# A change to a kernel

A Trainium2 kernel in raw Bass. Each change is traced through the code before it is run; then its result is given, and at the end why.

## The inputs

From the reference program:

~~~python
D_MODEL = 1024
BATCH = 1
SEQ = 256
DEPTH = 1
CHUNK = 64
Q_BLOCK = 2 * CHUNK
HEAD_DIM = 64
CONV_CH = 256
CONV_W = 3
SB_HEADS = 6
FOX_HEADS = 6
SB_DIM = SB_HEADS * HEAD_DIM
FOX_DIM = FOX_HEADS * HEAD_DIM
D_MIX = CONV_CH + SB_DIM + FOX_DIM
D_IN = 3 * CONV_CH + 3 * SB_DIM + 3 * FOX_DIM + FOX_HEADS
N_MOD = 6
N_EXPERTS = 32
TOP_K = 4
D_EXPERT = D_MODEL
SWIGLU_ALPHA = 1.702
SWIGLU_LIMIT = 7.0
EPS = 1e-6
DEPTH_2 = 2
CTX_LEN = 256
GRID_W = 64
NA_HEADS = 6
NA_WIN_ROWS = 8
NA_WIN_COLS = 16
GLA_HEADS = 4
GLA_DK = 32
GLA_DV = 64
GLA_RANK = 16
GLA_GATE_NORM = 16.0
GLA_CHUNK = 64
GQA_Q_HEADS = 6
GQA_KV_HEADS = 2
GQA_REP = GQA_Q_HEADS // GQA_KV_HEADS
Q_BLOCK_2 = 128
ROPE_THETA = 10000.0
ROPE_AXIS_PAIRS = HEAD_DIM // 4
FFN_HIDDEN = ((8 * D_MODEL + 3 * 256 - 1) // (3 * 256)) * 256
NA_W = NA_HEADS * HEAD_DIM
GLA_KW = GLA_HEADS * GLA_DK
GLA_VW = GLA_HEADS * GLA_DV
GQA_QW = GQA_Q_HEADS * HEAD_DIM
GQA_KVW = GQA_KV_HEADS * HEAD_DIM
LN_EPS = 1e-5
def setup_inputs(seed=0):
    out = dict(first_inputs(seed))
    for name, value in second_inputs(seed + 1).items():
        if name != "x":
            out[name + "_2"] = value
    return out
def setup_inputs(seed=0):
    import zlib
    import numpy as np
    out = dict(_drawn_inputs(seed))
    spreads = {}
    factors = {'sb_q_g': 5.863,
     'sb_k_g': 6.691,
     'fox_q_g': 6.221,
     'fox_k_g': 4.97,
     'router_b': 3.468,
     'b_mlp1': 8.0,
     'b_mlp2': 8.0,
     'ctx_2': 4.228,
     'b_ada_2': 5.556,
     'na_rpb_2': 64.0,
     'gla_wa2_2': 6.472,
     'gla_ba_2': 45.082,
     'gla_norm_w_2': 8.0,
     'gqa_qnorm_w_2': 8.0,
     'gqa_knorm_w_2': 8.0}
    for name, (base, spread) in spreads.items():
        noise = np.random.default_rng([zlib.crc32(name.encode()), seed]).standard_normal(out[name].shape)
        drawn = base * np.exp(spread * noise) if base else spread * noise
        out[name] = jnp.asarray(drawn.astype(out[name].dtype))
    for name, factor in factors.items():
        out[name] = (out[name] * factor).astype(out[name].dtype)
    return out
~~~

## The kernel

This version passes the check below. Parts that the changes do not touch are left out, as marked.

~~~python
from contextlib import ExitStack, contextmanager
import numpy as np
import concourse.bass as bass
from concourse import mybir
F32 = mybir.dt.float32
F32R = mybir.dt.float32r
U32 = mybir.dt.uint32
I32 = mybir.dt.int32
ALU = mybir.AluOpType
ACT = mybir.ActivationFunctionType
AX_X = mybir.AxisListType.X
P = 128
D = 1024
KC = D // P
S = 256
HD = 64
# ... lines 17 to 23 left out
GH, GDK, GDV = 4, 32, 64
# ... lines 25 to 30 left out
LEVELS = (128, 64, 32, 16, 8, 4, 2, 1)
COARSE = LEVELS[0:3]
EPS_RMS = 1e-6
# ... lines 34 to 38 left out
MOE_SLOTS, SHARED, RINGED = 6, 2, 2
EARLY = [j for j in range(MOE_SLOTS) if not SHARED <= j < SHARED + RINGED]
# ... lines 41 to 46 left out
NAQ, NAK, NAV, GLV, GAQ, GAK, GAV, TOKW = 0, 384, 768, 1152, 1408, 1792, 1920, 2048
SPAN = 2 * CW
# ... lines 49 to 54 left out
def shape_tables():
# ... lines 56 to 81 left out
    lo = np.clip(c - 8, 0, 48)
# ... lines 83 to 104 left out
    at, where = 0, {}
# ... lines 106 to 151 left out
        self.sem, self.base, self.count = sem, 0, 0
    def one(self):
        self.count += 1
        return 1
    def at(self, n):
        return self.base + n
class Builder:
    def __init__(self, nc, dram, where):
        self.nc, self.dram, self.where = nc, dram, where
        self.ctx = ExitStack()
        self.counters = []
        self.names = {}
    def sb(self, name, shape, dt=F32, ctx=None, side="left"):
        self.names[name] = self.names.get(name, 0) + 1
        if self.names[name] > 1:
            name += f"_{self.names[name]}"
        return (ctx or self.ctx).enter_context(self.nc.sbuf_tensor(name, shape, dt, side=side))
    def counter(self, name):
        s = Counter(self.ctx.enter_context(self.nc.semaphore(name)))
        self.counters.append(s)
        return s
# ... lines 173 to 178 left out
    def vec(self, name):
        at, n = self.where[name]
        return self.vecs[:, at:at + n]
    def tab(self, name):
        at, n = self.twhere[name]
        return self.tables[:, at:at + n]
    def allocate(self):
        nc = self.nc
        self.banks = self.ctx.enter_context(nc.psum_tensor("banks", [P, 8, 512], F32))
        self.bank = [self.banks[:, i, :] for i in range(8)]
# ... lines 189 to 192 left out
        self.sums_ready = self.counter("sums_ready")
        self.hi_ready = self.counter("hi_ready")
        self.lo_ready = self.counter("lo_ready")
        self.xhi_ready = self.counter("xhi_ready")
        self.xlo_ready = self.counter("xlo_ready")
        self.sums_taken = self.counter("sums_taken")
        self.pe_ready = self.counter("pe_ready")
        self.dve_ready = self.counter("dve_ready")
        self.act_ready = self.counter("act_ready")
        self.pool_ready = self.counter("pool_ready")
        self.dve_step = self.counter("dve_step")
        self.act_step = self.counter("act_step")
# ... lines 205 to 242 left out
        self.res_ready = self.counter("res_ready")
        self.half_summed = self.counter("half_summed")
        self.chunks_added = self.counter("chunks_added")
# ... lines 246 to 251 stand in the diff
        self.root_ready = self.counter("root_ready")
        self.normed = self.counter("normed")
        self.factors_ready = self.counter("factors_ready")
        self.even_done = self.counter("even_done")
        self.pair_added = self.counter("pair_added")
        self.res_scaled = self.counter("res_scaled")
        self.out_ready = self.counter("out_ready")
# ... lines 259 to 263 left out
        self.res = self.sb("res", [P, KC, 2 * S])
        self.h = self.sb("h", [P, KC, 2 * S])
        self.mod = self.sb("mod", [P, 6, KC, 2])
# ... lines 267 to 333 left out
    def refill(self, sp, chunks):
        end = min(self.next_issue + chunks, self.issue_end)
        for n in range(self.next_issue, end):
            if n >= SLOTS:
                counter, value = self.free_at[n - SLOTS]
                sp.wait_ge(counter.sem, value)
            for (kk, cc), src in self.plan[n]:
                sp.dma_start(self.piece(self.ring, n % SLOTS, *self.shape[n])[:, kk, cc], src)\
                    .then_inc(self.landed[n % SLOTS], 16)
        self.next_issue = end
    def plan_use(self, groups, whole=(), opened=0):
        v, split, first = self.sums_ready.count, self.lo_ready.count - opened, self.next_use
        for x, g in enumerate(groups):
            v += g
            self.done_at.append(v)
            if x in whole:
                self.free_at.append((self.sums_ready, v))
            else:
                split += 1
                self.free_at.append((self.lo_ready, split))
        self.next_use += len(groups)
        return first
# ... lines 356 to 367 left out
        (_, nv, _), k = side["chunks"][x]
        n, cond, bank = side["first"] + x, self.cond if nv == 1 else self.cond_pair, side["bank"]
# ... lines 370 to 378 left out
        (_, nv, _), _ = side["chunks"][x]
# ... lines 380 to 388 left out
        copy(self.line[:, :], side["bank"]).then_inc(self.rows_taken.sem, self.rows_taken.one())
    def side_bias(self, dve, side, x):
        (bias, nv, group), _ = side["chunks"][x]
# ... lines 392 to 403 left out
    def keep_warm(self, bank, count, width):
        w = self.tables[:, 0:width]
        for _ in range(count):
            self.nc.tensor.matmul(bank[:, 512 - width:512], self.tables[:, 0:P], w, start=True, stop=True,
                                  skip_group_check=True)
    def split_buffers(self, name, depth, ctx, side="left"):
        return [self.sb(f"{name}_{part}", [P, depth, KC, CW], F32R, ctx=ctx, side=side) for part in ("whi", "wlo")]
    def split_high(self, act, bufs, first, x):
        depth = bufs[0].shape[1]
        kn, width = self.shape[first + x]
        src, landed = self.slot(first + x)
        act.wait_ge(self.landed[(first + x) % SLOTS], landed)
        if x >= depth:
            act.wait_ge(self.sums_ready.sem, self.done_at[first + x - depth])
        self.nc.scalar.copy(self.piece(bufs[0], x % depth, kn, width), src)\
            .then_inc(self.hi_ready.sem, self.hi_ready.one())
    def split_low(self, dve, bufs, first, x, nth):
        depth = bufs[0].shape[1]
        kn, width = self.shape[first + x]
        src, _ = self.slot(first + x)
        dve.wait_ge(self.hi_ready.sem, self.hi_ready.at(nth))
        self.nc.vector.tensor_tensor(self.piece(bufs[1], x % depth, kn, width), src,
                                     self.piece(bufs[0], x % depth, kn, width).bitcast(F32), ALU.subtract)\
            .then_inc(self.lo_ready.sem, self.lo_ready.one())
# ... lines 428 to 434 left out
    def opening(self, bias, gain, bufs):
        nc = self.nc
        sums, total = self.bank[0][:, :], self.bank[5][:, 0:S]
        rstd = self.stat[:, 0, 0:S]
        c, pair = self.cond[:, :, 0:1], self.cond_pair[:, :, 0:2]
# ... lines 440 to 453 left out
            def _(pool):
                nc.gpsimd.memset(self.cond[:, :, :], 0.0).then_inc(self.pool_ready.sem, self.pool_ready.one())
                nc.gpsimd.memset(self.cond_pair[:, :, :], 0.0).then_inc(self.pool_ready.sem, self.pool_ready.one())
            @block.sync
            def _(sp):
                sp.dma_start(self.vecs[:, :], self.dram["vecs"]).then_inc(vecs_in.sem, 16)
                sp.dma_start(self.res[:, :, 0:S], self.dram["x"]).then_inc(self.rows_in.sem, 16)
                sp.dma_start(self.tables[:, 0:early], self.dram["tables"][:, 0:early]).then_inc(tables_in.sem, 16)
                for k in range(KC):
                    if k == BEHIND:
                        self.refill(sp, OPENED)
                    sp.dma_start(front[:, k, :], w_front[:, k, 0:FRONTW]).then_inc(front_in[k], 16)
                self.refill(sp, SLOTS - OPENED)
                self.load(sp, self.tables[:, early:], self.dram["tables"][:, early:])
                self.load(sp, self.res[:, :, S:2 * S], self.dram["ctx"])
# ... lines 469 to 531 left out
    def rms_modulate(self, gain, shift, scale, ahead):
        nc = self.nc
        total = self.bank[0][:, 0:S]
        rstd = self.stat[:, 0, 0:S]
        side = self.plan_rows([("b_ada0", 2, 0, 0, 4)], 6)
        with self.stage() as block:
            @block.sync
            def _(sp):
                ahead(sp)
# ... lines 541 to 550 stand in the diff
                dve.wait_ge(self.pe_ready.sem, self.pe_ready.at(1))
                nc.vector.tensor_scalar(rstd, total, 1.0 / D, EPS_RMS, ALU.mult, ALU.add)\
                    .then_inc(self.dve_ready.sem, self.dve_ready.one())
                dve.wait_ge(self.act_ready.sem, self.act_ready.at(1))
                for k in range(KC):
                    nc.vector.tensor_tensor(self.h[:, k, 0:S], self.res[:, k, 0:S], rstd,
                                                               ALU.mult)\
# ... lines 558 to 565 stand in the diff
                for x in range(4):
                    self.row_sums(pe, side, x)
# ... lines 568 to 580 stand in the diff
        return [self.sb(f"{name}_{part}", [P, KC, width], F32R, ctx=ctx) for part in ("xhi", "xlo")]
    def input_high(self, act, x, width):
        for k in range(0, KC, 2):
            self.nc.scalar.copy(x[0][:, k:k + 2, :], self.h[:, k:k + 2, 0:width])\
                .then_inc(self.xhi_ready.sem, self.xhi_ready.one())
    def input_low(self, dve, x, width):
        for k in range(0, KC, 2):
            dve.wait_ge(self.xhi_ready.sem, self.xhi_ready.at(k // 2 + 1))
            self.nc.vector.tensor_tensor(x[1][:, k:k + 2, :], self.h[:, k:k + 2, 0:width],
                                         x[0][:, k:k + 2, :].bitcast(F32), ALU.subtract)\
                .then_inc(self.xlo_ready.sem, self.xlo_ready.one())
    def project(self, layout, width, tok, feat, clear=None, constants=None, head=None, norms=None, bufs=None, opened=0):
# ... lines 593 to 597 left out
        for (k0, kn, outs), end in zip(layout, ends):
# ... lines 599 to 601 left out
        with ExitStack() as ctx, self.stage() as block:
# ... lines 603 to 606 left out
            def target(g, out):
                c0, c1, kind, _, _, n_tok = out
                return self.bank[g % 8][:, 0:c1 - c0] if kind == "tok" else self.bank[g % 8][0:c1 - c0, 0:n_tok]
            def products(i, g, out, k):
                c0, c1, kind, _, t, n_tok = out
                hi, lo = weights(i)
                for term, (wp, xp) in enumerate(((hi, x[0]), (lo, x[0]), (hi, x[1]))):
                    wk = wp[:, k - layout[i][0], c0:c1]
                    xk = xp[:, k, P * t:P * t + P] if kind == "tok" else xp[:, k, 0:n_tok]
                    a, b = (xk, wk) if kind == "tok" else (wk, xk)
                    mm = nc.tensor.matmul(target(g, out), a, b, start=(k == 0 and term == 0), stop=(k == KC - 1 and term == 2))
                return mm
            @block.tensor
            def _(pe):
                if head:
                    self.head_tensor(pe, head, width)
                    for j, (k0, k1) in enumerate(GROUPS):
                        i = k0 // KH
                        if k0 in (0, KH):
                            pe.wait_ge(self.lo_ready.sem, self.lo_ready.at(i + 1 - opened))
                        pe.wait_ge(self.xlo_ready.sem, self.xlo_ready.at(j + 1))
# ... lines 628 to 649 left out
            def _(act):
# ... lines 651 to 656 left out
                for i, (k0, kn, outs) in enumerate(layout):
# ... lines 658 to 665 left out
                    for j, out in enumerate(outs):
                        c0, c1, kind, place, t, n_tok = out
# ... lines 668 to 696 left out
                def _(pool):
                    clear(pool)
            @block.sync
            def _(sp):
                self.refill(sp, chunks)
                if opened:
                    sp.wait_ge(self.loaded, self.n_loaded)
                if constants:
                    sp.wait_ge(self.xlo_ready.sem, self.xlo_ready.at(len(GROUPS)))
                    constants(sp)
# ... lines 707 to 724 left out
            def _(act):
                for g in range(0, len(jobs), 2):
                    sources, rows, dst, *scaled = jobs[g]
                    act.wait_ge(self.pe_ready.sem, self.pe_ready.at(g + 1))
                    src = self.bank[g % banks][0:rows, 0:P * len(sources)]
                    gain = factor if factor else scaled[0] if scaled else None
                    (nc.scalar.activation(dst, src, ACT.Identity, scale=gain) if scaled else nc.scalar.copy(dst, src))\
                        .then_inc(self.act_ready.sem, self.act_ready.one())
            @block.vector
            def _(dve):
                for g in range(1, len(jobs), 2):
                    sources, rows, dst, *scaled = jobs[g]
                    dve.wait_ge(self.pe_ready.sem, self.pe_ready.at(g + 1))
                    src = self.bank[g % banks][0:rows, 0:P * len(sources)]
                    gain = factor if factor else scaled[0] if scaled else None
                    (nc.vector.tensor_scalar(dst, src, gain, None, ALU.mult) if scaled else nc.vector.tensor_copy(dst, src))\
                        .then_inc(self.dve_ready.sem, self.dve_ready.one())
# ... lines 742 to 760 left out
        nc, count, ident = self.nc, len(heads), self.tab("ident")
# ... lines 762 to 793 left out
        nc, count, step = self.nc, len(heads), self.dve_step
        scores, _, summed = self.bank[0:3]
# ... lines 796 to 822 left out
        nc, count, step = self.nc, len(heads), self.act_step
        scores, across, _ = self.bank[0:3]
# ... lines 825 to 850 left out
        nc, count, ident = self.nc, len(units), self.tab("ident")
# ... lines 852 to 883 left out
        nc, count = self.nc, len(units)
        scores, _, summed = self.bank[3:6]
# ... lines 886 to 904 left out
        nc, count = self.nc, len(units)
        scores, across, _ = self.bank[3:6]
# ... lines 907 to 937 left out
            def _(pool):
                ready = self.pool_ready
                for table, dst in (("strict01", sticks["kept"]), ("strictneg", sticks["hidden"])):
                    nc.gpsimd.tensor_copy(dst[:, 0:P], self.tab(table)[:, P:2 * P])
                    nc.gpsimd.tensor_copy(dst[:, P:3 * P], self.tab(table)[:, 0:2 * P]).then_inc(ready.sem, ready.one())
                nc.gpsimd.memset(sticks["carried"][:, :], 1.0).then_inc(self.pool_step.sem, self.pool_step.one())
                pool.wait_ge(self.pool_step.sem, self.pool_step.at(1))
                nc.gpsimd.memset(sticks["carried"][:, P - 1:P], 0.0).then_inc(ready.sem, ready.one())
            @block.tensor
            def _(pe):
                self.alternate((self.sticks_tensor(pe, heads, sticks), n_sticks), (self.units_tensor(pe, units, bufs), n_units),
                               (self.sides_tensor(pe, side), n_side))
            @block.sync
            def _(sp):
                self.refill(sp, SLOTS)
                self.moe_load(sp, EARLY[0], EARLY[0] % 2)
                self.refill(sp, len(side["chunks"]) - SLOTS)
            @block.vector
            def _(dve):
                self.alternate((self.sticks_vector(dve, heads, sticks), n_sticks), (self.units_vector(dve, units, bufs), n_units),
                               (self.sides_vector(dve, side), n_side))
            @block.scalar
            def _(act):
                self.alternate((self.sticks_scalar(act, heads, sticks), n_sticks), (self.units_scalar(act, units, bufs), n_units),
                               (self.sides_scalar(act, side), n_side))
    def alternate(self, *threads):
        done = [0] * len(threads)
        for _ in range(sum(pieces for _, pieces in threads)):
# ... lines 966 to 982 left out
        nc, count, ident = self.nc, len(steps), self.tab("ident")
# ... lines 984 to 1027 left out
    def pairs_vector(self, dve, steps, bufs, mask=None):
        nc, count = self.nc, len(steps)
# ... lines 1030 to 1056 left out
    def pairs_scalar(self, act, steps, bufs):
        nc, count = self.nc, len(steps)
        for i in range(count + 2):
            if i < count:
                for x in range(2):
# ... lines 1062 to 1065 left out
                    nc.scalar.activation(bufs["probs"][:, i % 2, x, 0:n], self.pair_scores(x, n), ACT.Exp,
                                         bias=bufs["peak"][:, i % 2, x:x + 1], accum_out=bufs["mass"][:, i % 4, x:x + 1])\
# ... lines 1068 to 1080 left out
        nc, count = self.nc, len(steps)
# ... lines 1082 to 1093 left out
        for x, (_, k) in enumerate(side["chunks"]):
# ... lines 1095 to 1102 left out
        for _ in range(side["pieces"]):
            yield
    def sides_vector(self, dve, side):
        for x, (_, k) in enumerate(side["chunks"]):
# ... lines 1107 to 1113 left out
    def out_project(self, width, vectors, scaled, sums=False, ahead=None):
        nc = self.nc
        n = self.plan_use([2] * 4)
        with ExitStack() as ctx, self.stage() as block:
# ... lines 1118 to 1120 left out
            def _(pe):
                self.keep_warm(self.bank[7], 3, 512)
                for g in range(KC):
                    i, c0 = g // 2, P * (g % 2)
                    hi, lo = (b[:, i % 3, :, c0:c0 + P] for b in bufs)
                    pe.wait_ge(self.lo_ready.sem, self.lo_ready.at(i + 1))
                    for k in range(KC):
                        if g == 0 and k % 2 == 0:
                            pe.wait_ge(self.xlo_ready.sem, self.xlo_ready.at(k // 2 + 1))
# ... lines 1130 to 1132 left out
                    mm.then_inc(self.sums_ready.sem, self.sums_ready.one())
# ... lines 1134 to 1136 left out
            def _(act):
                for i in range(4):
                    self.split_high(act, bufs, n, i)
                    if i == 0:
                        self.input_high(act, x, width)
                if sums:
                    self.sums_scalar(act, width)
            if sums:
                @block.gpsimd
                def _(pool):
                    self.sums_pool(pool, width, KC - 2)
            @block.vector
            def _(dve):
# ... lines 1150 to 1157 left out
                for g in range(KC):
                    dve.wait_ge(self.sums_ready.sem, self.sums_ready.at(g + 1))
# ... lines 1160 to 1163 left out
                    op.then_inc(self.res_ready.sem, self.res_ready.one())
# ... lines 1165 to 1169 left out
            def _(sp):
                if ahead:
                    ahead(sp)
                self.refill(sp, 4)
    def first_block(self):
        nc = self.nc
        with ExitStack() as moe, ExitStack() as first:
            bufs = self.split_buffers("pr", 2, first, "right")
            self.opening("b_ada", "norm1_g", bufs)
            self.moe_landed = [self.counter(f"moe_landed{i}").sem for i in range(MOE_SLOTS)]
# ... lines 1180 to 1186 stand in the diff
            tok = self.sb("b1_tok", [P, 2, 2310], ctx=ctx)
            conv = self.sb("b1_conv", [P, 6, S], ctx=ctx)
            vpad = self.sb("b1_vpad", [P, 2, S + 2], ctx=ctx)
            ytok = self.sb("b1_y", [P, 2, 2 * HEADS * HD], ctx=ctx)
# ... lines 1191 to 1197 left out
            self.project(layout, S, tok, [conv[:, i, :] for i in range(6)], bufs=bufs, opened=OPENED,
                         head=dict(norm=None, shift=0, scale=1, source=self.h))
# ... lines 1200 to 1203 left out
            self.transposes([([tok[:, t, HD * h:HD * h + HD] for h in (2 * i, 2 * i + 1) for t in range(2)], HD,
                              qk[0:HD, 2 * i:2 * i + 2, :], gain("sb_g", i, HD)) for i in range(6)]
                            + [([fox[:, t, h, :] for h in (2 * i, 2 * i + 1) for t in range(2)], 66,
                                qk[0:66, 12 + 2 * i:14 + 2 * i, :], gain("fox_g", i, 66)) for i in range(6)], banks=6)
            tok_v = lambda off, h, b: tok[:, b, off + HD * h:off + HD * h + HD]
            heads, units = [], []
            for h in range(HEADS):
                heads.append(dict(q=[qk[0:HD, h, P * t:P * t + P] for t in range(2)], key=qk[0:HD, 6 + h, :],
                                  values=[tok_v(768, h, b) for b in range(2)], out=ytok[:, 0:2, HD * h:HD * h + HD]))
                for t in range(2):
                    units.append(dict(
                        q=qk[0:HD + 2, 12 + h, P * t:P * t + P], key=qk[0:HD + 2, 18 + h, 0:P * (t + 1)],
                        add=(self.tab("causal")[:, P:2 * P], P * t), values=[tok_v(1920, h, b) for b in range(t + 1)],
                        out=ytok[:, t, 384 + HD * h:384 + HD * h + HD]))
# ... lines 1218 to 1224 stand in the diff
        ms = self.sb("b1_ms", [P, 2, 2, 12], ctx=ctx)
        fox = self.sb("b1_fox", [P, 2, 12, 66], ctx=ctx)
        lf = self.sb("b1_lf", [P, 3, 2, 6], ctx=ctx)
# ... lines 1228 to 1231 left out
        w = self.vec("conv_w").rearrange("p (c j) -> p c j", j=3)
        heads = lambda t, kind: tok[:, t, 1152 * kind:1152 * kind + 768].rearrange("p (h d) -> p h d", d=HD)
        squares = lambda t, kind: sq[:, 2 * t + kind, :].rearrange("p (h d) -> p h d", d=HD)
        with self.stage() as block:
            @block.gpsimd
            def _(pool):
# ... lines 1238 to 1254 left out
                pool.wait_ge(self.pe_ready.sem, self.pe_ready.at(1))
# ... lines 1256 to 1259 left out
            def _(sp):
                self.refill(sp, len(side["chunks"]))
            @block.tensor
            def _(pe):
# ... lines 1264 to 1270 left out
                mm.then_inc(self.pe_ready.sem, self.pe_ready.one())
# ... lines 1272 to 1280 left out
            def _(act):
                for t in range(2):
                    for kind in range(2):
                        nc.scalar.activation(squares(t, kind), heads(t, kind), ACT.Square)\
                            .then_inc(self.squared.sem, self.squared.one())
                act.wait_ge(self.dve_ready.sem, self.dve_ready.at(1))
                nc.scalar.activation(ms[:, :, :, :], ms[:, :, :, :], ACT.Ln)\
                    .then_inc(self.act_step.sem, self.act_step.one())
                act.wait_ge(self.act_step.sem, self.act_step.count)
                nc.scalar.activation(ms[:, :, :, :], ms[:, :, :, :], ACT.Exp, scale=-0.5)\
                    .then_inc(self.act_ready.sem, self.act_ready.one())
                act.wait_ge(self.dve_ready.sem, self.dve_ready.at(2))
                nc.scalar.activation(lf[:, 1, :, :], lf[:, 1, :, :], ACT.Exp, scale=-1.0)\
                    .then_inc(self.act_step.sem, self.act_step.one())
                act.wait_ge(self.act_step.sem, self.act_step.count)
                nc.scalar.activation(lf[:, 1, :, :], lf[:, 1, :, :], ACT.Ln, bias=1.0)\
                    .then_inc(self.act_ready.sem, self.act_ready.one())
            @block.vector
            def _(dve):
                step = self.dve_step
                for t in range(2):
                    for kind in range(2):
                        dve.wait_ge(self.squared.sem, self.squared.at(2 * t + kind + 1))
                        nc.vector.reduce_sum(ms[:, t, kind, :], squares(t, kind), AX_X).then_inc(step.sem, step.one())
# ... lines 1305 to 1307 left out
                dve.wait_ge(self.pe_ready.sem, self.pe_ready.at(1))
# ... lines 1309 to 1315 left out
                dve.wait_ge(self.act_ready.sem, self.act_ready.at(1))
# ... lines 1317 to 1319 left out
                for n, (t, kind) in enumerate(((0, 0), (0, 1), (1, 0), (1, 1))):
                    dst = heads(t, kind) if kind == 0 else fox[:, t, :, 0:HD]
                    nc.vector.tensor_tensor(dst, heads(t, kind), ms[:, t, kind, :].unsqueeze(2).to_broadcast([P, 12, HD]),
                                            ALU.mult).then_inc(step.sem, step.one())
                    if n == 0:
                        dve.wait_ge(self.act_ready.sem, self.act_ready.at(2))
                        nc.vector.scalar_tensor_tensor(
                            lf[:, 2, :, :].rearrange("p t h -> p (t h)"), lf[:, 0, :, :].rearrange("p t h -> p (t h)"), 0.0,
                            lf[:, 1, :, :].rearrange("p t h -> p (t h)"), ALU.min, ALU.subtract)\
                                .then_inc(self.dve_ready.sem, self.dve_ready.one())
                dve.wait_ge(self.pe_ready.sem, self.pe_ready.at(2))
                nc.vector.tensor_copy(fox[:, :, 0:6, 64], cum).then_inc(step.sem, step.one())
                nc.vector.memset(fox[:, :, 0:6, 65], 1.0).then_inc(step.sem, step.one())
                nc.vector.memset(fox[:, :, 6:12, 64], 1.0).then_inc(step.sem, step.one())
# ... lines 1334 to 1380 stand in the diff
            comb_t = self.sb("moe_comb_t", [EXPERTS, S], ctx=ctx)
            b2 = self.sb("moe_b2", [EXPERTS, D], ctx=ctx)
            self.item_place = self.sb("moe_item_place", [P, 2, ITEMW], ctx=ctx)
# ... lines 1384 to 1401 left out
    def moe_load(self, sp, j, expert):
        own = bass.ds(expert, 1)
        if j < KC:
            w = self.dram["w_mlp1"][0].rearrange("e (c p r) n -> e c p (r n)", p=P, r=2)[own, j // 2, :, :]
        else:
            w = self.dram["w_mlp2"][0].rearrange("e (c p r) n -> e c p (r n)", p=P, r=4)[own, (j - KC) // 2, :, :]
        sp.dma_start(self.moe_piece(j), w.rearrange("e p n -> (e p) n")).then_inc(self.moe_landed[j % MOE_SLOTS], 16)
# ... lines 1409 to 1424 left out
        after = self.sb("rt_after", [EXPERTS, 1], ctx=ctx)
# ... lines 1426 to 1628 left out
    def mixture(self, routing, comb_t, b2, ctx):
        nc = self.nc
        assert self.n_moe % SLOTS == 0 and self.n_moe == self.next_use
        slots, chunks, products, steps = MOE_SLOTS, 12, 7, 6
# ... lines 1633 to 1659 left out
        with self.stage() as block:
# ... lines 1661 to 1875 left out
            def _(dve):
# ... lines 1877 to 1928 left out
                def pair(i, tiles, tiles_next):
# ... lines 1930 to 1988 left out
        step = self.dve_step
# ... lines 1990 to 2005 left out
    def sums_scalar(self, act, width, ahead=0):
# ... lines 2007 to 2010 left out
    def sums_pool(self, pool, width, added, ahead=0):
        step = self.pool_step
        r = lambda k: self.res[:, k, 0:width]
        low, high, squares = self.h[:, KC - 1, 0:width], self.stat[:, 0, 0:width], self.h[:, 0, 0:width]
# ... lines 2015 to 2043 left out
    def norm_tensor(self, pe, width, added):
        nc, ones = self.nc, self.tab("ones")[:, 0:P]
        total, spread = self.bank[6][:, 0:width], self.bank[7][:, 0:width]
        mm = nc.tensor.matmul(total, ones, self.stat[:, 0, 0:width], start=True, stop=False)
# ... lines 2048 to 2060 left out
    def norm_vector(self, dve, width):
        nc, step = self.nc, self.dve_step
        total, spread = self.bank[6][:, 0:width], self.bank[7][:, 0:width]
# ... lines 2064 to 2089 left out
        self.nc.scalar.activation(rstd, rstd, ACT.Exp, scale=-0.5)\
            .then_inc(self.root_ready.sem, self.root_ready.one())
    def take_mean(self, eng, k0, k1, width):
        r = self.res_chunk(k0, k1, width)
        return eng.tensor_tensor(r, r, self.stat[:, 0, 0:width].unsqueeze(1).to_broadcast([P, k1 - k0, width]), ALU.subtract)
    def times_root(self, dve, k0, k1, width):
        r = self.res_chunk(k0, k1, width)
        self.nc.vector.tensor_tensor(r, r, self.stat[:, 1, 0:width].unsqueeze(1).to_broadcast([P, k1 - k0, width]), ALU.mult)\
            .then_inc(self.normed.sem, self.normed.one())
# ... lines 2099 to 2104 left out
    def head_vector(self, dve, head, x, width, low, low_next=None):
        nc, step = self.nc, self.dve_step
        norm, shift, scale = head["norm"], head["shift"], head["scale"]
# ... lines 2108 to 2133 left out
        for i, (k0, k1) in enumerate(GROUPS):
# ... lines 2135 to 2142 left out
            dve.wait_ge(self.xhi_ready.sem, self.xhi_ready.at(i + 1))
            nc.vector.tensor_tensor(x[1][:, k0:k1, :], self.h[:, k0:k1, 0:width], x[0][:, k0:k1, :].bitcast(F32),
                                    ALU.subtract).then_inc(self.xlo_ready.sem, self.xlo_ready.one())
# ... lines 2146 to 2149 left out
    def head_scalar(self, act, head, x, width, high, high_next=None, next_at=KH):
        nc, step = self.nc, self.act_step
        norm, shift, scale = head["norm"], head["shift"], head["scale"]
# ... lines 2153 to 2159 left out
        for i, (k0, k1) in enumerate(GROUPS):
            if high_next and k0 == next_at:
                high_next(act)
            if norm:
                act.wait_ge(self.normed.sem, self.normed.at(i + 1))
            for k in range(k0, k1):
                for v in range(width // S):
                    c = slice(S * v, S * v + S)
                    gain = self.amp[:, k:k + 1] if own else self.mod[:, scale, k, v:v + 1]
                    op = nc.scalar.activation(self.h[:, k, c], head["source"][:, k, c], ACT.Identity,
                                              bias=self.mod[:, shift, k, v:v + 1], scale=gain)
            op.then_inc(step.sem, step.one())
            act.wait_ge(step.sem, step.count)
            nc.scalar.copy(x[0][:, k0:k1, :], self.h[:, k0:k1, 0:width])\
                .then_inc(self.xhi_ready.sem, self.xhi_ready.one())
    def head_residual(self, act, head, k, width):
# ... lines 2176 to 2179 left out
        op = self.nc.scalar.activation(r, r, ACT.Identity, bias=b[:, k:k + 1], scale=g[:, k:k + 1])
        if k == KC - 1:
            op.then_inc(self.res_scaled.sem, self.res_scaled.one())
    def last_norm(self, width, gain, bias):
        nc, step = self.nc, self.dve_step
        g, b = self.vec(gain), self.vec(bias)
        with self.stage() as block:
            @block.tensor
            def _(pe):
                self.norm_tensor(pe, width, KC - 3)
            @block.vector
# ... lines 2191 to 2207 stand in the diff
                        .then_inc(self.out_ready.sem, self.out_ready.one())
# ... lines 2209 to 2215 stand in the diff
        nc = self.nc
        parts, pieces = len(passes), passes[0]
        fp, per = FC // parts, len(pieces)
        outs = 4 * per
        turn = fp + outs
        total = parts * turn
        with ExitStack() as ctx, self.stage() as block:
            hid = [self.sb(f"ff_hid_{part}", [P, fp, width], F32R, ctx=ctx) for part in ("hi", "lo")]
            sig = self.sb("ff_sig", [P, 2, width], ctx=ctx)
            bufs = self.split_buffers("ff", 2, ctx)
            x = self.split_input("ff", ctx, width)
            n = self.plan_use([1] * total)
            @block.tensor
            def _(pe):
                def gate_products(m, side, ks, bank):
                    hi, lo = (b[:, m % 2, :, P * side:P * side + P] for b in bufs)
# ... lines 2232 to 2237 left out
                pe.wait_ge(self.lo_ready.sem, self.lo_ready.at(1))
                for j, (k0, k1) in enumerate(GROUPS):
                    pe.wait_ge(self.xlo_ready.sem, self.xlo_ready.at(j + 1))
                    for side in range(2):
                        mm = gate_products(0, side, range(k0, k1), self.bank[side])
                mm.then_inc(self.sums_ready.sem, self.sums_ready.one())
                for part in range(parts):
                    at, last = part * turn, part == parts - 1
                    for f in range(1 if part == 0 else 0, fp):
                        pe.wait_ge(self.lo_ready.sem, self.lo_ready.at(at + f + 1))
# ... lines 2248 to 2253 left out
                        mm.then_inc(self.sums_ready.sem, self.sums_ready.one())
                    at += fp
                    for i in range(outs):
                        k0, k1 = pieces[i % per]
                        d0 = 2 * (i // per)
                        pe.wait_ge(self.lo_ready.sem, self.lo_ready.at(at + i + 1))
                        pe.wait_ge(self.sums_taken.sem, self.sums_taken.at(part * fp + (4 * ((fp - 1) // 4) + 1 if i == 0 else fp)))
                        for d in (d0, d0 + 1):
                            hi, lo = (b[:, (at + i) % 2, :, P * (d % 2):P * (d % 2) + P] for b in bufs)
# ... lines 2263 to 2297 left out
            def _(pool):
                self.sums_pool(pool, width, KC - 3, 1)
# ... lines 2300 to 2348 left out
            def _(sp):
                self.refill(sp, total)
    def norms_vector(self, dve, tok, rot, ms, asking, l):
        nc, step = self.nc, self.dve_step
# ... lines 2353 to 2369 left out
        for t in range(4):
# ... lines 2371 to 2386 left out
            for half in range(2):
                for axis in range(2):
                    c0, c1 = 32 * axis + 16 * half, 32 * axis + 16 * (1 - half)
# ... lines 2390 to 2403 left out
        self.nc.scalar.activation(m, m, ACT.Exp, scale=-0.5).then_inc(self.norms_rooted.sem, self.norms_rooted.one())
    def window_and_gates(self, l, v, steps, gq, gk, gg, lr, wa, tok, cum, near, tau, q2, k2, keys, state, levels,
                         first):
        nc = self.nc
        width = S * v
        context_out = l < LAYERS - 1
        side = self.plan_rows([(f"b_ada{l}", 2, 1, 0, KC)], 7)
        halves = 2 * (len(steps) + 2)
        n_gates, n_side = 20, side["pieces"]
        with ExitStack() as ctx, self.stage() as block:
# ... lines 2414 to 2420 left out
            def _(sp):
                self.refill(sp, len(side["chunks"]))
                sp.wait_ge(self.loaded, self.n_loaded)
            @block.gpsimd
            def _(pool):
                for _ in self.pairs_pool(pool, steps, bufs):
                    pass
# ... lines 2428 to 2465 left out
            def _(act):
                def gates():
                    for slot in range(n_gates):
# ... lines 2469 to 2473 left out
                        if slot == 3:
                            act.wait_ge(self.pe_ready.sem, self.pe_ready.at(2))
                            for c in range(2):
                                op = nc.scalar.activation(q2[:, c, :], self.bank[5 + c][:, 0:width], ACT.Identity,
                                                          scale=GDK ** -0.5)
# ... lines 2479 to 2585 left out
        halves = 2 * (len(steps) + 2)
# ... lines 2587 to 2589 left out
        low, split, fine = len(COARSE), 4, len(LEVELS) - len(COARSE)
# ... lines 2591 to 2614 left out
            def _(sp):
                self.refill(sp, len(side["chunks"]))
# ... lines 2617 to 2689 left out
                            nc.tensor.matmul(ms_bank[:, :], self.tab("halves"), out(1), start=True, stop=True)\
# ... lines 2691 to 2967 left out
~~~

## The check

Each version is built for the chip and then run in the instruction-level simulator with its race detector on. The run must end, and the outputs must be finite and agree with the reference within bounds. A version can fail by a data race, a semaphore race, a deadlock, NaN or inf, wrong values, a read of memory that it has not written, or a refusal by the build. The simulator fills memory that was never written with NaN and refuses most reads of bytes that still belong to an earlier tile. The race detector takes semaphore waits and drains, with what follows from them, as order. Queue order serves between TensorE's matmuls and transposes, except in the row-tile case below; on another engine it does not order a compute instruction's write after an earlier compute instruction's read, whatever the distance. It also counts as data races, when nothing orders them, two engines on one PSUM bank and 32-partition quadrant, reads included; two matmuls from different row tiles of one tiling mode into one bank and quadrant; and two Pool instructions in which different Q7 cores both read or both write the same 16 partitions, the cores being counted from each operand's start partition. A wait on an engine's compute instruction covers its earlier compute instructions. Most reads of SBUF or PSUM bytes last written under another tensor's name are refused, padding included.

## Change 1, to the kernel above

~~~diff
--- before.py
+++ after.py
@@ -246,6 +246,7 @@
         self.squares_added = self.counter("squares_added")
         self.centred = self.counter("centred")
         self.squared = self.counter("squared")
+        self.squares = [self.counter(f"squares{c}") for c in range(4)]
         self.norm_summed = self.counter("norm_summed")
         self.mean_ready = self.counter("mean_ready")
         self.variance_ready = self.counter("variance_ready")
@@ -541,10 +542,6 @@
                 self.refill(sp, len(side["chunks"]))
             @block.vector
             def _(dve):
-                for k in range(KC):
-                    nc.vector.tensor_tensor(self.h[:, k, S:2 * S], self.res[:, k, 0:S],
-                                                               self.res[:, k, 0:S], ALU.mult)\
-                                                                   .then_inc(self.dve_ready.sem, self.dve_ready.one())
                 nc.vector.scalar_tensor_tensor(
                     self.amp[:, :], self.mod[:, scale, :, 0], 1.0, self.vec(gain), ALU.add, ALU.mult)\
                         .then_inc(self.dve_ready.sem, self.dve_ready.one())
@@ -558,8 +555,7 @@
                                                                    .then_inc(self.dve_ready.sem, self.dve_ready.one())
             @block.tensor
             def _(pe):
-                for k in range(KC):
-                    pe.wait_ge(self.dve_ready.sem, self.dve_ready.at(k + 1))
+                for k in (0, KC - 1):
                     mm = nc.tensor.matmul(total, self.tab("ones")[:, 0:P], self.h[:, k, S:2 * S],
                                           start=(k == 0), stop=(k == KC - 1))
                 mm.then_inc(self.pe_ready.sem, self.pe_ready.one())
@@ -568,13 +564,13 @@
                 self.keep_warm(self.bank[5], 2, 512)
             @block.scalar
             def _(act):
-                act.wait_ge(self.dve_ready.sem, self.dve_ready.at(KC + 2))
+                act.wait_ge(self.dve_ready.sem, self.dve_ready.at(2))
                 nc.scalar.activation(rstd, rstd, ACT.Ln).then_inc(self.act_step.sem, self.act_step.one())
                 act.wait_ge(self.act_step.sem, self.act_step.count)
                 nc.scalar.activation(rstd, rstd, ACT.Exp, scale=-0.5)\
                     .then_inc(self.act_ready.sem, self.act_ready.one())
                 for k in range(KC):
-                    act.wait_ge(self.dve_ready.sem, self.dve_ready.at(KC + 3 + k))
+                    act.wait_ge(self.dve_ready.sem, self.dve_ready.at(3 + k))
                     nc.scalar.activation(self.h[:, k, 0:S], self.h[:, k, 0:S], ACT.Identity,
                                          bias=self.mod[:, shift, k, 0:1], scale=self.amp[:, k:k + 1])
     def split_input(self, name, ctx, width):
@@ -1180,7 +1176,7 @@
             self.moe_more = [self.sb("moe_ring", [P, 2 * KC, CW], ctx=moe)]
             self.mixers(bufs, first)
             self.moe_more += [self.sb("moe_ring", [P, 2 * KC, CW], ctx=moe) for _ in range(2)]
-            self.out_project(S, 1, False, ahead=lambda sp: [self.moe_load(sp, j, j % 2) for j in EARLY[1:3]])
+            self.norm_out_project(lambda sp: [self.moe_load(sp, j, j % 2) for j in EARLY[1:3]])
             self.experts()
     def mixers(self, bufs, first):
         with ExitStack() as ctx:
@@ -1218,7 +1214,6 @@
             self.attention(heads, units, self.plan_rows([("b_ada", 1, 1, 4, KC), ("b_ada", 1, 2, 0, KC)], 6))
             self.transposes([([ytok[:, t, P * (2 * i + c):P * (2 * i + c) + P] for c in range(2) for t in range(2)], P,
                               self.h[:, 2 + 2 * i:4 + 2 * i, 0:S]) for i in range(3)])
-            self.group_norm()
     def conv_and_gates(self, tok, conv, vpad, ctx):
         nc = self.nc
         sq = self.sb("b1_sq", [P, 4, 768], ctx=ctx)
@@ -1334,47 +1329,126 @@
                 nc.vector.tensor_scalar(fox[:, :, 6:12, 65], cum, -1.0, None, ALU.mult)\
                     .then_inc(step.sem, step.one())
         self.fox = fox
-    def group_norm(self):
+    def norm_out_project(self, ahead):
         nc = self.nc
+        n = self.plan_use([2] * 4)
         with ExitStack() as ctx, self.stage() as block:
+            bufs = self.split_buffers("op", 3, ctx)
+            xhi, xlo = self.split_input("op", ctx, S)
             sq = self.sb("gn_sq", [P, KC, S], ctx=ctx)
+            eps = self.sb("gn_eps", [P, 1], ctx=ctx)
+            pair = lambda buf, c: buf[:, 2 * c:2 * c + 2, 0:S]
+            def square(eng, c):
+                eng.tensor_tensor(pair(sq, c), pair(self.h, c), pair(self.h, c), ALU.mult)\
+                    .then_inc(self.squares[c].sem, self.squares[c].one())
+            @block.gpsimd
+            def _(pool):
+                nc.gpsimd.memset(eps[:, :], EPS_RMS).then_inc(self.pool_ready.sem, self.pool_ready.one())
+                for c in (2, 3):
+                    square(nc.gpsimd, c)
+                total = self.h[:, 0, S:2 * S]
+                for k in range(1, KC - 1):
+                    pool.wait_ge(self.squared.sem, self.squared.at(k + 1))
+                    if k > 1:
+                        pool.wait_ge(self.squares_added.sem, self.squares_added.count)
+                    nc.gpsimd.tensor_tensor(total, total, self.h[:, k, S:2 * S], ALU.add)\
+                        .then_inc(self.squares_added.sem, self.squares_added.one())
+                pool.wait_ge(self.squares_added.sem, self.squares_added.count)
+            @block.tensor
+            def _(pe):
+                def products(g, c):
+                    i, c0 = g // 2, P * (g % 2)
+                    hi, lo = (b[:, i % 3, :, c0:c0 + P] for b in bufs)
+                    for k in (2 * c, 2 * c + 1):
+                        for term, (wp, xp) in enumerate(((hi, xhi), (lo, xhi), (hi, xlo))):
+                            mm = nc.tensor.matmul(self.bank[g][:, 0:S], wp[:, k, :], xp[:, k, :],
+                                                  start=(k == 0 and term == 0), stop=(k == KC - 1 and term == 2))
+                    return mm
+                self.keep_warm(self.bank[3], 1, 512)
+                for c in range(4):
+                    pe.wait_ge(self.squares[c].sem, self.squares[c].at(1))
+                    nc.tensor.matmul(self.bank[4 + c][:, :], self.tab("halves"), pair(sq, c), start=True, stop=True)\
+                        .then_inc(self.pe_ready.sem, self.pe_ready.one())
+                self.keep_warm(self.bank[3], 4, 512)
+                pe.wait_ge(self.lo_ready.sem, self.lo_ready.at(1))
+                for c in range(4):
+                    pe.wait_ge(self.xlo_ready.sem, self.xlo_ready.at(c + 1))
+                    for g in range(2):
+                        mm = products(g, c)
+                        if c == 3:
+                            mm.then_inc(self.sums_ready.sem, self.sums_ready.one())
+                for g in range(2, KC):
+                    pe.wait_ge(self.lo_ready.sem, self.lo_ready.at(g // 2 + 1))
+                    for c in range(4):
+                        mm = products(g, c)
+                    mm.then_inc(self.sums_ready.sem, self.sums_ready.one())
+            @block.scalar
+            def _(act):
+                def log(c):
+                    act.wait_ge(self.pe_ready.sem, self.pe_ready.at(c + 1))
+                    nc.scalar.activation(pair(sq, c), self.bank[4 + c][:, :].rearrange("p (c t) -> p c t", t=S), ACT.Ln,
+                                         bias=eps[:, 0:1], scale=1.0 / HD).then_inc(self.act_step.sem, self.act_step.one())
+                def root(c):
+                    act.wait_ge(self.act_step.sem, self.act_step.at(c + 1))
+                    nc.scalar.activation(pair(sq, c), pair(sq, c), ACT.Exp, scale=-0.5)\
+                        .then_inc(self.act_ready.sem, self.act_ready.one())
+                def high(c):
+                    act.wait_ge(self.dve_ready.sem, self.dve_ready.at(c + 1))
+                    nc.scalar.copy(pair(xhi, c), pair(self.h, c)).then_inc(self.xhi_ready.sem, self.xhi_ready.one())
+                self.split_high(act, bufs, n, 0)
+                act.wait_ge(self.pool_ready.sem, self.pool_ready.at(1))
+                log(0)
+                log(1)
+                root(0)
+                log(2)
+                root(1)
+                log(3)
+                root(2)
+                high(0)
+                root(3)
+                for c in range(1, 4):
+                    high(c)
+                for i in range(1, 4):
+                    self.split_high(act, bufs, n, i)
+                for k in range(KC):
+                    act.wait_ge(self.res_ready.sem, self.res_ready.at(k + 1))
+                    nc.scalar.activation(self.h[:, k, S:2 * S], self.res[:, k, 0:S], ACT.Square)\
+                        .then_inc(self.squared.sem, self.squared.one())
             @block.vector
             def _(dve):
-                for c in range(4):
-                    y = self.h[:, 2 * c:2 * c + 2, 0:S]
-                    nc.vector.tensor_tensor(sq[:, 2 * c:2 * c + 2, :], y, y, ALU.mult)\
-                        .then_inc(self.dve_ready.sem, self.dve_ready.one())
-                for c in range(4):
-                    dve.wait_ge(self.pe_ready.sem, self.pe_ready.at(c + 1))
-                    nc.vector.tensor_scalar(
-                        sq[:, 2 * c:2 * c + 2, :], self.bank[c][:, :].rearrange("p (c t) -> p c t", t=S),
-                        1.0 / HD, EPS_RMS, ALU.mult, ALU.add).then_inc(self.dve_ready.sem, self.dve_ready.one())
-                for c in range(4):
+                def norm(c):
                     dve.wait_ge(self.act_ready.sem, self.act_ready.at(c + 1))
                     for k in (2 * c, 2 * c + 1):
-                        nc.vector.scalar_tensor_tensor(self.h[:, k, 0:S], self.h[:, k, 0:S],
-                                                       self.vec("out_norm_g")[:, k:k + 1], sq[:, k, :],
-                                                       ALU.mult, ALU.mult)
-            @block.tensor
-            def _(pe):
-                self.keep_warm(self.bank[4], 2, 512)
-                for c in range(4):
-                    pe.wait_ge(self.dve_ready.sem, self.dve_ready.at(c + 1))
-                    nc.tensor.matmul(self.bank[c][:, :], self.tab("halves"),
-                                                       sq[:, 2 * c:2 * c + 2, :], start=True, stop=True)\
-                                                           .then_inc(self.pe_ready.sem, self.pe_ready.one())
-                self.keep_warm(self.bank[4], 6, 512)
-            @block.scalar
-            def _(act):
-                for c in range(4):
-                    v = sq[:, 2 * c:2 * c + 2, :]
-                    act.wait_ge(self.dve_ready.sem, self.dve_ready.at(4 + c + 1))
-                    nc.scalar.activation(v, v, ACT.Ln).then_inc(self.act_step.sem, self.act_step.one())
-                for c in range(4):
-                    v = sq[:, 2 * c:2 * c + 2, :]
-                    act.wait_ge(self.act_step.sem, self.act_step.count - 3 + c)
-                    nc.scalar.activation(v, v, ACT.Exp, scale=-0.5)\
-                        .then_inc(self.act_ready.sem, self.act_ready.one())
+                        op = nc.vector.scalar_tensor_tensor(self.h[:, k, 0:S], self.h[:, k, 0:S],
+                                                            self.vec("out_norm_g")[:, k:k + 1], sq[:, k, :],
+                                                            ALU.mult, ALU.mult)
+                    op.then_inc(self.dve_ready.sem, self.dve_ready.one())
+                def low(c):
+                    dve.wait_ge(self.xhi_ready.sem, self.xhi_ready.at(c + 1))
+                    nc.vector.tensor_tensor(pair(xlo, c), pair(self.h, c), pair(xhi, c).bitcast(F32), ALU.subtract)\
+                        .then_inc(self.xlo_ready.sem, self.xlo_ready.one())
+                for c in range(2):
+                    square(nc.vector, c)
+                self.split_low(dve, bufs, n, 0, 1)
+                for c in range(3):
+                    norm(c)
+                low(0)
+                norm(3)
+                for c in range(1, 4):
+                    low(c)
+                for i in range(1, 3):
+                    self.split_low(dve, bufs, n, i, i + 1)
+                for g in range(KC):
+                    dve.wait_ge(self.sums_ready.sem, self.sums_ready.at(g + 1))
+                    r = self.res[:, g, 0:S]
+                    nc.vector.scalar_tensor_tensor(r, self.bank[g][:, 0:S], self.mod[:, 2, g, 0:1], r, ALU.mult, ALU.add)\
+                        .then_inc(self.res_ready.sem, self.res_ready.one())
+                    if g == 1:
+                        self.split_low(dve, bufs, n, 3, 4)
+            @block.sync
+            def _(sp):
+                ahead(sp)
+                self.refill(sp, 4)
     def experts(self):
         with ExitStack() as ctx:
             comb = self.sb("moe_comb", [P, 2, EXPERTS], ctx=ctx)
@@ -2191,17 +2265,21 @@
             def _(dve):
                 self.norm_last(dve, width)
                 self.norm_vector(dve, width)
-                self.take_mean(nc.vector, 0, 4, width).then_inc(step.sem, step.one())
-                self.take_mean(nc.vector, 4, 8, width).then_inc(step.sem, step.one())
-                dve.wait_ge(self.root_ready.sem, self.root_ready.at(1))
-                dve.wait_ge(step.sem, step.count)
-                for k in range(0, KC, 2):
-                    self.times_root(dve, k, k + 2, width)
+                for k0 in (0, 4):
+                    self.take_mean(nc.vector, k0, k0 + 4, width).then_inc(step.sem, step.one())
+                    dve.wait_ge(step.sem, step.count)
+                    dve.wait_ge(self.root_ready.sem, self.root_ready.at(1))
+                    for k in range(k0, k0 + 4, 2):
+                        self.times_root(dve, k, k + 2, width)
+                dve.wait_ge(self.normed.sem, self.normed.at(KC // 2))
+                r = self.res[:, KC - 1, 0:width]
+                nc.vector.tensor_scalar(r, r, g[:, KC - 1:KC], b[:, KC - 1:KC], ALU.mult, ALU.add)\
+                    .then_inc(self.res_scaled.sem, self.res_scaled.one())
             @block.scalar
             def _(act):
                 self.norm_square(act, width)
                 self.norm_root(act, width)
-                for k in range(KC):
+                for k in range(KC - 1):
                     act.wait_ge(self.normed.sem, self.normed.at(k // 2 + 1))
                     r = self.res[:, k, 0:width]
                     nc.scalar.activation(r, r, ACT.Identity, bias=b[:, k:k + 1], scale=g[:, k:k + 1])\
@@ -2209,7 +2287,9 @@
             @block.sync
             def _(sp):
                 for k in range(0, KC, 2):
-                    sp.wait_ge(self.out_ready.sem, self.out_ready.at(k + 2))
+                    sp.wait_ge(self.out_ready.sem, self.out_ready.at(min(k + 2, KC - 1)))
+                    if k == KC - 2:
+                        sp.wait_ge(self.res_scaled.sem, self.res_scaled.at(1))
                     self.load(sp, self.dram["out"][:, k:k + 2, :], self.res[:, k:k + 2, 0:S])
                 sp.wait_ge(self.loaded, self.n_loaded)
     def feed_forward(self, width, vectors, head, passes):
~~~

### Trace

1. The hunks in order.
   - Allocation: four new counters `squares0` to `squares3`.
   - `rms_modulate`: DVE squaring of `res` into `h[:, k, S:2S]` goes; PE sums only k = 0 and 7 into bank 0; ACT thresholds become `at(2)` and `at(3 + k)`.
   - `first_block`: `out_project` is replaced by `norm_out_project`.
   - `mixers`: `group_norm()` goes.
   - `norm_out_project`: one stage with `op` buffers, `gn_sq`, `gn_eps`, all eight banks, all five queues.
   - `last_norm`: mean and root are interleaved by halves; DVE scales chunk 7 and raises `res_scaled`; ACT scales 0 to 6; SP waits change.

2. Counter arithmetic. `at(n)` adds a base; `.count` is absolute. The base update sits in left-out lines, but `pe_ready.at(1)` in many stages requires it per stage. `squares[c]` is raised once, by DVE for c = 0, 1 and by Pool for c = 2, 3. Could two engines meet one wait? Each has its own semaphore, so no.

3. Squares to logs. `square` reads `h[:, 2c:2c+2, 0:S]`, whose writers finished in earlier stages, and fills `sq` of 8 x 256 floats. PE waits `squares[c].at(1)`, then writes bank 4+c (4, 5, 6, 7) and raises `pe_ready` to c+1. `log(c)` waits for that before reading bank 4+c and overwriting `sq`. While ACT reads bank 4, PE may write 5 or warm bank 3, never 4. `eps` is read as a [P, 1] bias; Pool's memset raises `pool_ready` and ACT waits `at(1)` first. Ln of x/64 + 1e-6 equals the old DVE expression. All `sq` bytes and the `eps` column are written under their own names.

4. ACT order is split_high(0), log0, log1, root0, log2, root1, log3, root2, high0, root3, high1 to high3. `root(c)` waits `act_step.at(c + 1)`: only logs raise it, so root0 waits 1, root2 waits 3, root3 waits 4. This is the completion wait that a same-engine read after write needs, and it closes the pairs.

5. Does the interleaving lock? DVE runs square0, square1, split_low(0), norm0, norm1, norm2, low0, norm3, low1 to low3. split_low(0) needs `hi_ready` 1, the first ACT operation. norm0 to norm2 need `act_ready` 1 to 3, all raised before high0. high0 needs `dve_ready` 1 from norm0; low0 needs `xhi_ready` 1; norm3 needs root3, which follows high0. high3 needs `dve_ready` 4, then low3 needs `xhi_ready` 4. No circle.

6. Writes over earlier reads. norm2 writes `h` chunks 4 and 5, which Pool read when squaring. `act_ready` 3 implies log2, `pe_ready` 3 and `squares[2]`, so Pool has finished. norm0 against DVE's own square0 has the same chain. high(c) waits on the second of two norm operations, which covers the first. low(c) reads DVE's own `h`, ordered through `xhi_ready`, which followed `dve_ready`.

7. PE products. g = 0 and 1 use banks 0 and 1, with `lo_ready` 1 and `xlo_ready` c+1. At c = 3 bank 0's last product raises `sums_ready` to 1, bank 1's raises it to 2. Starts occur only at k = 0, term 0; stops at k = 7, term 2. Banks 4 to 7 are rewritten for g = 4 to 7: has ACT left them? PE has passed `xlo_ready` 4, which follows `xhi_ready` 4, an ACT copy after log3. Bank 3's warming is PE against PE, in queue order. Middle trip g = 5 waits `lo_ready` 3; last g = 7 waits 4.

8. The fourth weight chunk. `plan_use([2] * 4)` gives done values count+2, +4, +6, +8. Depth is 3, so split_high(3) waits count+2, met after g = 1. It overwrites slot 0, which g = 0, 1 used. DVE handles g = 0, then g = 1, then split_low(3), waiting `hi_ready` 4. ACT reaches it without needing any `res_ready`. PE g = 6 waits `lo_ready` 4; DVE has no earlier wait on g = 6. Ring slots are freed at `lo_ready` values in the same order. This also closes.

9. Residual and RMS sum. DVE reads bank g after `sums_ready` g+1 and raises `res_ready`. ACT waits k+1 and writes `h[:, k, S:2S]`, raising `squared`. Pool's k = 1 waits 2, covering chunks 0 and 1; k = 4 waits 5 and its own prior add; k = 6 waits 7 and its own prior add. Total in chunk 0 is squares 0 to 6; chunk 7 stays separate. Chunks 0 and 7 in `rms_modulate` therefore sum all eight. Pool touches SBUF only. The stage's end closes ACT's last square and Pool's total; its lines are left out, but earlier stages hand `h` over the same way without other waits. The lines between the stages in `experts` are left out as well. Gate `mod[:, 2, g, 0:1]` has a legal shape; the former expression is left out.

10. `rms_modulate` counts. amp makes `dve_ready` 1, the mean write makes 2, multiplication k makes 3 + k. ACT waits 2, then 3 to 10. PE has no wait on this stage's DVE because its inputs predate the stage. DVE waits `pe_ready` 1 before bank 0. Writes go to `h[:, k, 0:S]`, disjoint from PE's reads of S:2S. The counts agree.

11. `last_norm`. First half: take_mean 0 to 3, wait on step, root, then times_root 0 and 2, giving `normed` 1 and 2. Second half gives 3 and 4. DVE waits `normed` 4 before scaling chunk 7, closing its read after write. ACT touches chunks 0 to 6; k = 6 also waits 4, disjoint from chunk 7. SP waits `out_ready` 2, 4, 6, 7, and before the last store `res_scaled` 1. ACT raises exactly 7. No store precedes a write.

12. Space. The output stage gains 8 KiB for `gn_sq` plus a small padded `gn_eps`, while the three `moe_ring` tensors (16 KiB each if CW is 256), 48 KiB of weight buffers and 16 KiB of inputs are live. Tables and ring sizes are left out, so no total can be formed. The four extra semaphores likewise cannot be counted. Both remain a residual build risk. New operands are legal: ACT and DVE read PSUM, Pool does not.

13. Weighing: no data race, semaphore race or cycle follows from the printed lines, and the arithmetic is equivalent up to rounding. The riskiest new access is PE's rewrite of banks 4 to 7 after ACT's logs, closed by `pe.wait_ge(self.xlo_ready.sem, self.xlo_ready.at(c + 1))` at c = 3. The forecast is a pass, with SBUF space the main doubt.

Verdict before the run: it passes the check (chance of passing: 84 in 100).

### Result

The version passed the check. It also gave the right result on a Trainium2 chip.

## Why change 1 passed

A near version failed with a data race:

~~~text
RaceCondition: Single-core race (core 0)
READ(h) without proper synchronization with prior op WRITE(h) which is Pool instruction #33, but this READ is only synchronized with Pool instructions through #32.
Prior Instruction I-1760 :  PL TensorTensor wait:S[squares_added]>=5 out=[dt.float32@h_set+256:[[4096, 128], [1, 256]]] in=[dt.float32@h_set+256:[[4096, 128], [1, 256]], dt.float32@h_set+3328:[[4096, 128], [1, 256]]] op=AluOpType.add  update:S[squares_added]++1
[cut]
~~~

From that version to this one:

~~~diff
--- before.py
+++ after.py
@@ -1354,4 +1354,5 @@
                     nc.gpsimd.tensor_tensor(total, total, self.h[:, k, S:2 * S], ALU.add)\
                         .then_inc(self.squares_added.sem, self.squares_added.one())
+                pool.wait_ge(self.squares_added.sem, self.squares_added.count)
             @block.tensor
             def _(pe):
~~~

The easiest place to break is the hand-over of the running sum in chunk 0 of `h[:, k, S:2 * S]`. Pool adds chunks 1 to 6 into `total`, six adds. Each add after the first waits for the one before it, so nothing inside the loop waits for the sixth. The closing `pool.wait_ge(self.squares_added.sem, self.squares_added.count)` does, and puts that add's completion ahead of whatever Pool signals afterwards.

The near version differs by that one line. Its message names the last add: it waits `squares_added>=5`, writes at `h_set+256` (chunk 0, second half) and reads `h_set+3328`, which is 6 x 512 + 256, chunk 6. The later read of `h` was ordered only through Pool instruction #32, while the add is #33. The message cuts off the reader. The matmul in `rms_modulate` with k = 0 is likely, since it reads `h[:, 0, S:2 * S]` and has no wait of its own.

The deciding rule comes from the message and the check: a read of another engine's result needs waits or drains, with what follows from them, that cover the producing instruction, and being issued earlier is not enough. The Trainium skill's PSUM page agrees that a later sequencer-only signal does not prove completion. The other banks and counters close by their waits, and the chip run was right.

The trace in hindsight. The forecast was right, but the decisive hand-over was closed by the wrong cause. Step 9 is false where it says "The stage's end closes ACT's last square and Pool's total": for Pool's total the near run shows coverage only through #32, and the sixth add, #33, is closed by the added wait on `squares_added`, which step 9 never quotes. Its support, "earlier stages hand `h` over the same way", rested on left-out lines. Step 13 ranked the rewrite of banks 4 to 7 as riskiest, though the near failure lay in the sum. Steps 3 to 8 did sound work on banks, buffers and waits. The passing result settles the doubts of step 12 on space and semaphores, and shows that the checker found ACT's last square ordered, by lines not printed.

To carry over. When a stage moves a running sum onto Pool and a later stage reads it with no wait of its own, check that a wait or an explicit drain covers the last add, since waits placed before each add stop one short.
